# A change to a kernel

A Trainium2 kernel in raw Bass for eight cores. Each change is traced through the code before it is run; then its result is given, and at the end why.

## The inputs

From the reference program:

~~~python
D_MODEL = 1024
BATCH = 1
SEQ = 1024
DEPTH = 1
N_MEM = 256
MLSTM_HEADS = 4
MLSTM_HEAD_DIM = D_MODEL // 8
SB_HEADS = 4
SB_HEAD_DIM = D_MODEL // 16
MEM_HEADS = 4
MEM_HEAD_DIM = D_MODEL // 16
D_MLSTM = MLSTM_HEADS * MLSTM_HEAD_DIM
D_SB = SB_HEADS * SB_HEAD_DIM
D_MEMX = MEM_HEADS * MEM_HEAD_DIM
D_MIX = D_MLSTM + D_SB + D_MEMX
CONV_WIDTH = 4
CHUNK = 128
Q_BLOCK = 128
EPS = 1e-6
SPLIT_SIZES = (D_MLSTM,) * 5 + (MLSTM_HEADS, MLSTM_HEADS) + (D_SB,) * 4 + (D_MEMX,) * 2
D_IN = sum(SPLIT_SIZES)
kernel_name = "hybrid_mlstm_stickbreak_memxattn_layer"
_drawn_inputs = setup_inputs
def setup_inputs(seed: int = 0) -> dict:
    key = jax.random.key(seed)
    ks = jax.random.split(key, 16)
    f32 = jnp.float32
    nrm = lambda k, s: jax.random.normal(k, s, f32)
    return {
        "x": nrm(ks[0], (BATCH, SEQ, D_MODEL)),
        "mem": nrm(ks[1], (BATCH, N_MEM, D_MODEL)),
        "g_pre": 1.0 + 0.05 * nrm(ks[2], (D_MODEL,)),
        "w_in": nrm(ks[3], (D_MODEL, D_IN)) * D_MODEL ** -0.5,
        "conv_w": nrm(ks[4], (CONV_WIDTH, 2 * D_MLSTM)) * CONV_WIDTH ** -0.5,
        "conv_b": 0.01 * nrm(ks[5], (2 * D_MLSTM,)),
        "i_bias": 0.1 * nrm(ks[6], (MLSTM_HEADS,)),
        "f_bias": jnp.linspace(3.0, 6.0, MLSTM_HEADS, dtype=f32) + 0.1 * nrm(ks[7], (MLSTM_HEADS,)),
        "g_mlstm_head": 1.0 + 0.05 * nrm(ks[8], (D_MLSTM,)),
        "g_sb_head": 1.0 + 0.05 * nrm(ks[9], (D_SB,)),
        "g_mem_head": 1.0 + 0.05 * nrm(ks[10], (D_MEMX,)),
        "g_mem": 1.0 + 0.05 * nrm(ks[11], (D_MODEL,)),
        "w_mem_kv": nrm(ks[12], (D_MODEL, 2 * D_MEMX)) * D_MODEL ** -0.5,
        "w_out": nrm(ks[13], (D_MIX, D_MODEL)) * D_MIX ** -0.5,
        "g_post": 1.0 + 0.05 * nrm(ks[14], (D_MODEL,)),
    }
def setup_inputs(seed=0):
    import zlib
    import numpy as np
    out = dict(_drawn_inputs(seed))
    spreads = {}
    factors = {'conv_b': 21.575,
     'i_bias': 200.0,
     'g_mlstm_head': 15.199,
     'g_sb_head': 4.649,
     'g_mem_head': 4.639,
     'g_mem': 3.259}
    for name, (base, spread) in spreads.items():
        noise = np.random.default_rng([zlib.crc32(name.encode()), seed]).standard_normal(out[name].shape)
        drawn = base * np.exp(spread * noise) if base else spread * noise
        out[name] = __import__('jax').numpy.asarray(drawn.astype(out[name].dtype))
    for name, factor in factors.items():
        out[name] = (out[name] * factor).astype(out[name].dtype)
    return out
~~~

## The kernel

This version passes the check below. Parts that the changes do not touch are left out, as marked.

~~~python
from contextlib import ExitStack
import concourse.bass as bass
from concourse import mybir
ALU = mybir.AluOpType
ACT = mybir.ActivationFunctionType
AX_X = mybir.AxisListType.X
F32 = mybir.dt.float32
F32R = mybir.dt.float32r
BF16 = mybir.dt.bfloat16
NCORES = 8
P = 128
S = 1024
D = 1024
KT = D // P
NT = S // P
OWN = NT - 1
PRIOR = S - P
HALF = 512
NM = 256
H = 4
DH = 128
DA = 64
CW = 4
VW = DH + 1
HALO = 4
NQ = P + HALO
EPS = 1e-6
NEG = -1e30
C_QM, C_KM, C_VM, C_OM, C_ZM, C_IF = 0, 512, 1024, 1536, 2048, 2560
C_QS, C_KS, C_VS, C_ZS, C_QC, C_ZC = 2568, 2824, 3080, 3336, 3592, 3848
PT_CW, PT_CB, PT_GPRE, PT_GMEM, PT_GHEAD, N_PT = 0, 32, 40, 48, 56, 64
# ... lines 32 to 40 stand in the diff
             "z_m0": C_ZM, "z_m1": C_ZM + PW}
IN_PANELS = list(PANEL_COL)
# ... lines 43 to 50 stand in the diff
BANK |= {"q_sc": 0, "k_m00": 2, "k_m01": 3, "k_m10": 0, "q_m0": 2, "q_m1": 3, "k_m11": 1}
V_ORDER = [OWN] + list(range(OWN))
BANK |= {f"v_m0_{t}": (n + 2) % 4 for n, t in enumerate(V_ORDER)}
BANK |= {"q_m2": 0, "q_m3": 1, "k_m20": 2, "k_m21": 3, "z_sc": 0, "k_m30": 2, "k_m31": 3}
BANK |= {f"v_m1_{OWN}": 1, "oz0": 0}
BANK |= {f"v_m1_{t}": (1, 2, 3)[t % 3] for t in range(OWN)}
BANK |= {"oz1": 0, "out_b": 3, "out_a": 2}
# ... lines 58 to 64 stand in the diff
PASSES = ((0, 0), (1, 0), (0, 1))
CONV = [("k", 0), ("q", 0), ("q", 1), ("k", 1), ("q", 2), ("q", 3), ("k", 2), ("k", 3)]
ROUNDS = [(0, 1), (2, 3), (4, 5), (6,)]
def hybrid_block(nc, x, x_t, gate_in, mem, mem_t, params, w_in, w_ks, w_vs, w_mem, w_out, g_post, out):
    with ExitStack() as ctx:
        def sem(name):
            return ctx.enter_context(nc.semaphore(name))
        at = {"next": -(-nc.sbuf_base // 64) * 64}
        size = {F32: 4, F32R: 4, BF16: 2}
        def region(nbytes):
            base = at["next"]
            at["next"] = base + -(-nbytes // 64) * 64
            assert at["next"] <= nc.sbuf_top, (at["next"], nc.sbuf_top)
            return {"at": base, "end": at["next"], "base": base}
        def place(reg, name, shape, dt=F32):
            n = size[dt]
            for d in shape[1:]:
                n *= d
            t = nc.alloc_sbuf_tensor_at(name, shape, dt, offset=reg["at"])
            reg["at"] += -(-n // 64) * 64
            assert reg["at"] <= reg["end"], name
            return t
        def again(reg, skip=0):
            return {"at": reg["base"] + skip, "end": reg["end"]}
        PANEL = KT * PW * 4
        r_ht = region(2 * KT * S * 4)
        r_slots = [region(2 * PANEL) for _ in range(3)]
        r_kst, r_t, r_k = region(2 * PANEL), region(2 * KT * VSW * 4), region(H * S * 4)
        r_v = [region(NT * 2 * VW * 4) for _ in range(2)]
        r_bc = region(S * 4)
        r_c = {"at": at["next"], "end": nc.sbuf_top}
        ht = place(r_ht, "ht", [P, 2, KT, S], F32R)
        x_raw = place(again(r_ht, KT * S * 4), "x_raw", [P, KT, S])
        w_hi_of, w_lo_of, w_raw_of = {}, {}, {}
        def panel_at(home, reg, name, width=PW):
            n = KT * width * 4
            w_hi_of[home] = place(again(reg), f"{name}_hi", [P, KT, width], F32R)
            w_lo_of[home] = place(again(reg, n), f"{name}_lo", [P, KT, width], F32R)
            w_raw_of[home] = place(again(reg, n), f"{name}_raw", [P, KT, width])
        for i in range(3):
            panel_at(f"S{i}", r_slots[i], f"w{i}")
# ... lines 106 to 111 stand in the diff
            home = home_of(name)
            if home[0] == "H":
                n = int(home[1])
                return ht[:, i, :, PW * n:PW * n + PW]
            return (w_hi_of, w_lo_of)[i][home][:, :, :]
        def w_raw(name):
            home = home_of(name)
            if home[0] == "H":
                n = int(home[1])
                return x_raw[:, :, PW * n:PW * n + PW]
            return w_raw_of[home][:, :, :]
        mt = place(again(r_kst), "mt", [P, 2, KT, NM], F32R)
        m_raw = place(again(r_kst, KT * NM * 4), "m_raw", [P, KT, NM])
        k_stack = place(again(r_kst), "k_stack", [P, H, S], F32R)
        xr_03 = place(again(r_slots[0]), "xr_03", [P, 4, D])
        q = again(r_t)
        sb_room = [place(q, f"sb_room{i}", [P, S]) for i in range(3)]
        k_m = place(again(r_k), "k_m", [P, H, S])
        xr_45 = place(again(r_k), "xr_45", [P, 2, D])
        k_s = place(again(r_k, 2 * S * 4), "k_s", [P, 2, S])
        ks_low = place(again(r_k, 2 * S * 4), "ks_low", [P, 2, S], F32R)
# ... lines 133 to 138 left out
        v_s = place(again(r_v[1]), "v_s", [P, NT, H * DA])
# ... lines 140 to 175 left out
        q_c = place(q, "q_c", [P, 2, P])
# ... lines 177 to 210 left out
        rso = place(r_c, "rso", [P, 1])
        ps = ctx.enter_context(nc.psum_tensor("ps", [P, 8 * HALF], F32))
        def bank(b, n=HALF, off=0, parts=P):
# ... lines 214 to 220 stand in the diff
        ident_ready, consts_ready, warm_ready = sem("ident_ready"), sem("consts_ready"), sem("warm_ready")
        ks_hi, ks_lo, hi_done, lo_done, m_hi, m_lo = (sem(n) for n in (
            "ks_hi", "ks_lo", "hi_done", "lo_done", "m_hi", "m_lo"))
        sq_act, sq_dve, means_ready, factors_ready, bc_done, bc_ready = (sem(n) for n in (
            "sq_act", "sq_dve", "means_ready", "factors_ready", "bc_done", "bc_ready"))
        norms_ready = sem("norms_ready")
        kc_copied, ks_copied, kc_scaled, ks_scaled, ks_high, ks_lowed = (sem(n) for n in (
            "kc_copied", "ks_copied", "kc_scaled", "ks_scaled", "ks_high", "ks_lowed"))
        ks_moved = [sem(f"ks_moved{h}") for h in range(H)]
        qt_ready, qt_done, q_ready, q_low = sem("qt_ready"), sem("qt_done"), sem("q_ready"), sem("q_low")
        w_hi, w_lo, w_lo_pool = sem("w_hi"), sem("w_lo"), sem("w_lo_pool")
        pj_done = sem("pj_done")
        bank_free = [sem(f"bank_free{b}") for b in range(4)]
        fabs_ready, fsoft, lf_ready, sums_done, gm_ready, gmt_done, mrow_ready = (sem(n) for n in (
            "fabs_ready", "fsoft", "lf_ready", "sums_done", "gm_ready", "gmt_done", "mrow_ready"))
        ct_done, cols_log, cols_ready, dm_masked, d_ready = (sem(n) for n in (
            "ct_done", "cols_log", "cols_ready", "dm_masked", "d_ready"))
        mem_scores_done, mx_ready, p_ready = sem("mem_scores_done"), sem("mx_ready"), sem("p_ready")
        p_turned, pct_ready, mem_sums_done = (sem(n) for n in ("p_turned", "pct_ready", "mem_sums_done"))
        z_done, k_ready, b_ready, a_ready, t_done, t_copied, av_done, os_ready = (sem(n) for n in (
            "z_done", "k_ready", "b_ready", "a_ready", "t_done", "t_copied", "av_done", "os_ready"))
        cv_scaled, cv_first, cv_sum, cv_sig, cv_out = (sem(n) for n in (
            "cv_scaled", "cv_first", "cv_sum", "cv_sig", "cv_out"))
        zsc_sig, y_sc = sem("zsc_sig"), sem("y_sc")
        ones_set = sem("ones_set")
        v_ready = [sem(f"v_ready{p}") for p in range(2)]
        kt_done, kw_ready, kv_done = sem("kt_done"), sem("kw_ready"), sem("kv_done")
        st_done, sd_ready, n_done, ns_first, cst_ready, inter_done, ns_done = (sem(n) for n in (
            "st_done", "sd_ready", "n_done", "ns_first", "cst_ready", "inter_done", "ns_done"))
        oz_sig, z_gated, g_done, y_m = (sem(n) for n in ("oz_sig", "z_gated", "g_done", "y_m"))
        yt_done, yt_high, yt_low = sem("yt_done"), sem("yt_high"), sem("yt_low")
        out_squared, res_ready = sem("out_squared"), sem("res_ready")
        self_act, self_dve, self_pool = sem("self_act"), sem("self_dve"), sem("self_pool")
        class Chain:
            def __init__(self, eng, s):
                self.eng, self.s, self.n = eng, s, 0
            def __call__(self, ins):
                ins.then_inc(self.s, 1)
# ... lines 259 to 277 left out
        def _(sp):
# ... lines 279 to 281 left out
            def panel(name, after=()):
                assert name == PANELS[len(fetched)], name
                before = [n for n in fetched if HOME[n] == HOME[name]]
                fetched.append(name)
                if before and before[-1] in LAST_USE:
                    sp.wait_ge(pj_done, G[LAST_USE[before[-1]]] + 1)
                src = (w_mem[("mem_k", "mem_v").index(name)] if name in ("mem_k", "mem_v") else w_vs if name == "v_s"
                       else w_out[int(name[3])] if name[:3] == "out" else w_in[IN_PANELS.index(name)])
                sp.dma_start(w_raw(name), src).then_inc(s_raw[HOME[name]], 16)
            fetched.append("k_s")
            for n, (k, tok) in enumerate(X_PARTS):
                sp.dma_start(x_raw[:, k, tok], x_t[k][:, tok]).then_inc(s_xt[n], 16)
            panel("mem_k")
            sp.dma_start(m_raw[:, :, :], mem_t).then_inc(s_mt, 16)
            panel("mem_v")
            panel("v_s")
            sp.dma_start(xr_45[:, :, :], x3[:, 4:6, :]).then_inc(s_x[0], 16)
            sp.dma_start(xr_67[:, :, :], x3[:, 6:8, :]).then_inc(s_x[1], 16)
            sp.dma_start(mraw[:, :, :], mem3).then_inc(s_mem, 16)
            sp.wait_ge(pj_done, G["k_s11"] + 1)
# ... lines 302 to 311 stand in the diff
                             head_part(ks_low, h)[:, h // 2, :].bitcast(F32)).then_inc(ks_moved[h], 16)
            panel("q_m0")
            panel("v_m0")
# ... lines 315 to 328 stand in the diff
            sp.dma_start(gpost[:, :], bass.AP(g_post.tensor, 0, [[0, P], [1, D]])).then_inc(s_end, 16)
            panel("out2")
            panel("out3")
            sp.wait_ge(pj_done, G["v_m1_1"] + 1)
            panel("out0")
            sp.wait_ge(pj_done, G["v_m1_3"] + 1)
            panel("out1")
            for half in range(2):
                sp.wait_ge(res_ready, half + 1)
                cs = slice(HALF * half, HALF * half + HALF)
                sp.dma_start(out[:, cs], result[:, cs]).then_inc(s_result, 16)
            sp.wait_ge(s_result, 32)
        @block.gpsimd
        def _(pool):
# ... lines 343 to 363 left out
            for name in LOW_POOL:
                pool.wait_ge(w_hi, SPLIT.index(name) + 1)
                raw, hi, lo = w_raw(name), w_part(name, 0), w_part(name, 1)
                for k in range(0, KT, 2):
                    ks = slice(k, k + 2)
                    ins = pool.tensor_tensor(lo[:, ks, :], raw[:, ks, :], hi[:, ks, :].bitcast(F32), ALU.subtract)
                ins.then_inc(w_lo_pool, 1)
        @block.tensor
        def _(pe):
            htp, mtp = (ht[:, 0], ht[:, 1]), (mt[:, 0], mt[:, 1])
            def wait_high(name):
                pe.wait_ge(w_hi, SPLIT.index(name) + 1)
            def wait_low(name):
                if name in LOW_POOL:
                    pe.wait_ge(w_lo_pool, LOW_POOL.index(name) + 1)
                else:
                    pe.wait_ge(w_lo, SPLIT.index(name) + 1)
            def open_group(name):
                before = [n for n in GROUPS[:G[name]] if BANK[n] == BANK[name]]
# ... lines 383 to 395 stand in the diff
                if first == 0:
# ... lines 397 to 418 stand in the diff
            for _ in range(WARM_UP):
                last = pe.matmul(bank(7, P), ident[:, :], ident[:, :], start=True, stop=True)
            last.then_inc(warm_ready, 1)
            def keys_of(half, a, first, end):
                features(f"k_s{half}{a}", "k_s", a, slice(HALF * half, HALF * half + HALF), first, end)
            def keys_low(n):
                pe.wait_ge(ks_lo, n + 1)
                for half in range(2):
# ... lines 427 to 434 stand in the diff
                        for a in range(2):
                            keys_of(half, a, 2 * k + i, 2 * k + i + 1)
# ... lines 437 to 439 left out
            for half in range(2):
                for a in range(2):
                    keys_of(half, a, LOW + 4, 3 * KT)
            pe.wait_ge(m_lo, KT)
            for n in range(2):
                features(f"mem_k{n}", "mem_k", n, slice(0, NM), src=mtp)
            for t in range(2):
                tokens(f"mem_v{t}", ("mem_v",), t, mtp)
# ... lines 448 to 455 left out
            def gate_sums():
                pe.wait_ge(lf_ready, 1)
                pe.wait_ge(consts_ready, 1)
                pe.matmul(bank(7, OWN * H, H), tri[:, 0, :], lf[:, 0:OWN, :], start=True, stop=False,
                          skip_group_check=True)
                pe.matmul(bank(7, OWN * H), ones[:, :], lf_behind[:, :, :], start=False, stop=False,
                          skip_group_check=True)
                pe.matmul(bank(7, H, NT * H), tri[:, 1, :], lf[:, OWN, :], start=False, stop=True,
                          skip_group_check=True).then_inc(sums_done, 1)
# ... lines 465 to 476 left out
            def maxima_turned():
                pe.wait_ge(gm_ready, 1)
                pe.transpose(bank(7, P, 0, H), gm[:, :], ident[:, :])
                pe.transpose(bank(7, P, P, H), la[:, OWN, :], ident[:, :]).then_inc(gmt_done, 1)
# ... lines 481 to 502 left out
            def sb_turn(h, part):
                pe.wait_ge(a_ready, h + 1)
                if h or part:
                    pe.wait_ge(t_copied, 2 * h + part)
# ... lines 507 to 512 left out
            def sb_values(h):
# ... lines 514 to 519 left out
                last.then_inc(av_done, 1)
            def own_queries(m):
                b, panel, a = open_group(f"q_m{m}"), f"q_m{m // 2}", m % 2
                tok = slice(PRIOR - HALO, S)
# ... lines 524 to 531 left out
                last.then_inc(pj_done, 1)
# ... lines 533 to 558 left out
            def own_scores(p):
                for a in (2 * p, 2 * p + 1):
                    pe.wait_ge(cv_out, max(conv_no("k", a), conv_no("q", a)))
                if p == 0:
                    pe.wait_ge(t_copied, 2 * H)
                else:
                    pe.wait_ge(yt_high, 2)
                    pe.wait_ge(yt_low, 2)
                for n, h in enumerate((2 * p, 2 * p + 1)):
                    last = pe.matmul(bank(6, P, P * n), k_m[:, h, PRIOR:S], q_m[:, h, :], start=True, stop=True)
                last.then_inc(st_done, 1)
# ... lines 570 to 595 left out
            def add_state(p, r):
# ... lines 597 to 601 left out
                for j, t in enumerate(ROUNDS[r]):
                    for i in range(2):
                        last = pe.matmul(bank(5, VW, VW * i), kw[:, r % 2, 2 * j + i, :], v_m[p][:, t, i, :],
                                         start=(t == 0 and i == 0), stop=(t == OWN - 1 and i == 1),
                                         skip_group_check=True)
# ... lines 607 to 619 left out
            def turn_m(p):
# ... lines 621 to 624 left out
                else:
                    pe.wait_ge(sd_ready, 2)
                for n in range(2):
# ... lines 628 to 634 stand in the diff
            key_part(0, 0, 1)
            maxima_turned()
            mem_scores()
# ... lines 638 to 663 left out
            def values(p, t):
                for part in range(3):
                    token_part(f"v_m{p}_{t}", f"v_m{p}", t, part)
# ... lines 667 to 694 left out
            own_scores(0)
            turn_keys(0, 3)
            add_state(0, 2)
            key_part(2, 1, 1)
# ... lines 699 to 712 stand in the diff
            turn_keys(1, 0)
            values(1, 3)
            turn_keys(1, 1)
            add_state(1, 0)
            values(1, 4)
            turn_keys(1, 2)
            add_state(1, 1)
# ... lines 720 to 749 stand in the diff
                    for n, (i, j) in enumerate(PASSES):
                        ins = pe.matmul(bank(BANK["out_a"]), y_part(k, i), htp[j][:, k, 0:HALF],
                                        start=(first and k == ks[0] and n == 0),
                                        stop=(last_of_all and k == ks[-1] and n == 2))
                return ins
# ... lines 755 to 757 left out
            open_group("out_a")
            wait_low("out1")
            output_a(early, True, False)
            open_group("out_b")
            wait_low("out3")
# ... lines 763 to 767 left out
            output_b([2, 3], False, True).then_inc(pj_done, 1)
            output_a([2, 3], False, True).then_inc(pj_done, 1)
        @block.scalar
        def _(act):
            chain = Chain(act, self_act)
# ... lines 773 to 781 stand in the diff
                assert name == SPLIT[len(raised)], name
                raised.append(name)
                act.wait_ge(s_raw[HOME[name]], 16 * sum(HOME[n] == HOME[name] and n != "k_s"
                                                        for n in PANELS[:PANELS.index(name) + 1]))
                func(w_part(name, 0), w_raw(name), ACT.Copy).then_inc(w_hi, 1)
            def x_high(n):
                k, tok = X_PARTS[n]
                act.wait_ge(s_xt[n], 16)
                func(ht[:, 0, k, tok], x_raw[:, k, tok], ACT.Copy, scale=pt[:, PT_GPRE + k:PT_GPRE + k + 1]
                     ).then_inc(hi_done, 1)
            def copy_group(name, dst, n, copied, count):
                act.wait_ge(pj_done, G[name] + 1)
                func(dst, bank(BANK[name], n), ACT.Copy).then_inc(copied, 1)
                act.wait_ge(copied, count)
                act.sem_inc(bank_free[BANK[name]], 1)
            def squares(src, t):
                chain(func(ps[:, 4 * HALF:6 * HALF], src, ACT.Square, accum_out=ssx[:, t:t + 1]))
# ... lines 799 to 814 stand in the diff
                func(mt[:, 0, k, :], m_raw[:, k, :], ACT.Copy, scale=pt[:, PT_GMEM + k:PT_GMEM + k + 1]
                     ).then_inc(m_hi, 1)
            for half in range(2):
                for a in range(2):
                    copy_group(f"k_s{half}{a}", k_s[:, a, HALF * half:HALF * half + HALF], HALF, ks_copied,
                               2 * half + a + 1)
            high("mem_v")
            high("v_s")
            act.wait_ge(s_x[0], 16)
            squares(xr_45[:, 0, :], 4)
            for n in range(2):
                copy_group(f"mem_k{n}", k_c[:, n, :], NM, kc_copied, n + 1)
# ... lines 827 to 830 left out
            for n in range(2):
                copy_group(f"mem_v{n}", v_c[:, n, :], NM, kc_copied, n + 3)
            act.wait_ge(s_x[2], 16)
            squares(xr_03[:, 0, :], 0)
            squares(xr_03[:, 2, :], 2)
            act.wait_ge(means_ready, 1)
# ... lines 837 to 844 stand in the diff
            for h in range(H):
                act.wait_ge(ks_scaled, h // 2 + 1)
                func(head_part(k_stack, h)[:, h, :], head_part(k_s, h)[:, h // 2, :], ACT.Copy).then_inc(ks_high, 1)
# ... lines 848 to 851 left out
            own_rs = rsx[:, OWN:OWN + 1]
            act.wait_ge(pj_done, G["q_sc"] + 1)
            b = BANK["q_sc"]
            for i in range(2):
                func(q_twice[:, :, i, :], bank(b, PW).rearrange("p (h e) -> p h e", h=H), ACT.Copy, scale=own_rs)
            func(sq[:, 0:PW], bank(b, PW, PW), ACT.Copy, scale=own_rs).then_inc(qt_ready, 1)
# ... lines 858 to 861 left out
            func(q_c[:, :, :].rearrange("p m t -> p (m t)"), bank(4, PW), ACT.Copy).then_inc(q_ready, 1)
# ... lines 863 to 875 left out
            def conv_first(kind, a):
                src, first, dst, c = conv_tile(kind, a)
# ... lines 878 to 880 left out
            def conv_sigmoid(kind, a):
                src, first, dst, c = conv_tile(kind, a)
                act.wait_ge(cv_sum, conv_no(kind, a))
                func(src[:, first:], dst, ACT.Sigmoid).then_inc(cv_sig, 1)
            z = ps[:, 4 * HALF:6 * HALF]
            def sb_keep(h):
                act.wait_ge(z_done, h + 1)
                if h >= 2:
                    act.wait_ge(av_done, h - 1)
# ... lines 890 to 894 left out
            def copy_values(p, n, t):
                name = f"v_m{p}_{t}"
                act.wait_ge(pj_done, G[name] + 1)
                func(v_m[p][:, t, :, 0:DH], bank(BANK[name], PW).rearrange("p (h e) -> p h e", h=2), ACT.Copy,
                     scale=rsx[:, t:t + 1]).then_inc(v_ready[p], 1)
                act.wait_ge(v_ready[p], n + 1)
                act.sem_inc(bank_free[BANK[name]], 1)
            def turned_shares(part):
                act.wait_ge(p_turned, part + 1)
                func(pc_t[:, HALF * part:HALF * part + HALF], bank(6), ACT.Copy).then_inc(pct_ready, 1)
# ... lines 905 to 933 left out
            copy_values(0, 0, V_ORDER[0])
            conv_sigmoid("q", 0)
            conv_sigmoid("q", 1)
            copy_values(0, 1, V_ORDER[1])
            high("k_m1")
            for n, t in enumerate(V_ORDER[2:4]):
                copy_values(0, n + 2, t)
            conv_sigmoid("k", 1)
# ... lines 942 to 949 stand in the diff
            conv_first("q", 2)
            conv_first("q", 3)
            conv_sigmoid("q", 2)
            conv_sigmoid("q", 3)
            high("o_m0")
            conv_first("k", 2)
            act.wait_ge(pj_done, G["z_sc"] + 1)
            func(gates[:, HALF:D], bank(BANK["z_sc"]), ACT.Sigmoid, scale=own_rs).then_inc(zsc_sig, 1)
            conv_sigmoid("k", 2)
            high("z_m0")
# ... lines 960 to 966 stand in the diff
                act.wait_ge(pj_done, G[f"oz{p}"] + 1)
                if p:
                    act.wait_ge(z_gated, 1)
# ... lines 970 to 976 stand in the diff
            copy_values(1, 3, V_ORDER[3])
            high("out3")
            copy_values(1, 4, V_ORDER[4])
# ... lines 980 to 987 stand in the diff
            turned_high(3, yt_m[1], PW, 2)
            act.wait_ge(pj_done, G["out_b"] + 1)
            func(bank(4), bank(BANK["out_b"]), ACT.Square, accum_out=sso[:, 0:1]).then_inc(out_squared, 1)
            act.wait_ge(pj_done, G["out_a"] + 1)
            func(bank(5), bank(BANK["out_a"]), ACT.Square, accum_out=sso[:, 1:2]).then_inc(out_squared, 1)
# ... lines 993 to 997 left out
        def _(dve):
# ... lines 999 to 1003 left out
            def x_low(n):
                k, tok = X_PARTS[n]
                dve.wait_ge(hi_done, n + 1)
                dve.scalar_tensor_tensor(out=ht[:, 1, k, tok], in0=x_raw[:, k, tok],
                                         scalar=pt[:, PT_GPRE + k:PT_GPRE + k + 1],
                                         in1=ht[:, 0, k, tok].bitcast(F32), op0=ALU.mult, op1=ALU.subtract
                                         ).then_inc(lo_done, 1)
            lowered = []
            def low(name):
                assert name == SPLIT[len(lowered)], name
                lowered.append(name)
                dve.wait_ge(w_hi, SPLIT.index(name) + 1)
                dve.tensor_tensor(w_part(name, 1), w_raw(name), w_part(name, 0).bitcast(F32), ALU.subtract
                                  ).then_inc(w_lo, 1)
            dve.wait_ge(s_par, 16)
            for n, (k, tok) in enumerate(X_PARTS):
# ... lines 1020 to 1026 stand in the diff
            low("mem_k")
            for k in range(KT):
                dve.wait_ge(m_hi, k + 1)
# ... lines 1030 to 1032 left out
            low("mem_v")
# ... lines 1034 to 1036 left out
            low("v_s")
# ... lines 1038 to 1049 left out
            def low_part_of_keys(h):
                dve.wait_ge(ks_high, h + 1)
                dve.tensor_tensor(head_part(ks_low, h)[:, h // 2, :], head_part(k_s, h)[:, h // 2, :],
                                  head_part(k_stack, h)[:, h, :].bitcast(F32), ALU.subtract).then_inc(ks_lowed, 1)
            def values_scaled(t):
                dve.wait_ge(pj_done, G[f"v_s{t}"] + 1)
                b = BANK[f"v_s{t}"]
                dve.tensor_scalar(gt[:, t, :], bank(b, GW, PW), rsx[:, t:t + 1], None, ALU.mult)
                chain(dve.tensor_scalar(v_s[:, t, :], bank(b, PW), rsx[:, t:t + 1], None, ALU.mult))
                dve.sem_inc(bank_free[b], 1)
            for t in range(4):
# ... lines 1061 to 1069 stand in the diff
                dve.tensor_tensor(k_s[:, m, :], k_s[:, m, :], rs_bc[:, :], ALU.mult).then_inc(ks_scaled, 1)
            values_scaled(6)
            low_part_of_keys(0)
            values_scaled(7)
# ... lines 1074 to 1089 left out
            for h in range(H):
                ins = dve.tensor_tensor_scan(lf_behind[:, ::-1, h], ones[:, 0:OWN], lf[:, OWN - 1::-1, h], 0.0,
                                             ALU.mult, ALU.add)
            ins.then_inc(lf_ready, 1)
# ... lines 1094 to 1106 left out
            dve.tensor_tensor(la[:, OWN, :], la[:, OWN, :], bank(7, H, NT * H), ALU.subtract).then_inc(gm_ready, 1)
# ... lines 1108 to 1127 left out
            dve.tensor_copy(cols[:, NT + 1, :], la[:, OWN, :]).then_inc(cols_log, 1)
            dve.tensor_tensor(dm[:, :, :], bank(7).rearrange("p (h t) -> p h t", h=H),
                              maskd[:, :].unsqueeze(1).broadcast_to([P, H, P]), ALU.add).then_inc(dm_masked, 1)
            def conv_scale(kind, a):
                src = conv_tile(kind, a)[0]
                if kind == "q":
                    b = BANK[f"q_m{a}"]
                    dve.wait_ge(pj_done, G[f"q_m{a}"] + 1)
# ... lines 1136 to 1138 left out
                    dve.tensor_tensor(src, src, rs_bc[:, PRIOR - HALO:S], ALU.mult).then_inc(cv_scaled, 1)
                else:
                    b = BANK[f"k_m{a}0"]
                    dve.wait_ge(pj_done, G[f"k_m{a}1"] + 1)
                    dve.tensor_tensor(src, ps[:, b * HALF:b * HALF + S], rs_bc[:, :], ALU.mult).then_inc(cv_scaled, 1)
# ... lines 1144 to 1146 left out
            def conv_taps(kind, a):
                src, first, dst, c = conv_tile(kind, a)
                width = S if kind == "k" else NQ
                dve.wait_ge(cv_first, conv_no(kind, a))
                for j in (2, 1, 0):
# ... lines 1152 to 1154 left out
                    ins = dve.scalar_tensor_tensor(out=o, in0=src[:, max(first - back, 0):width - back], scalar=w,
# ... lines 1156 to 1158 left out
                ins.then_inc(cv_sum, 1)
            def conv_gate(kind, a):
                src, first, dst, c = conv_tile(kind, a)
                dve.wait_ge(cv_sig, conv_no(kind, a))
                dve.scalar_tensor_tensor(out=dst, in0=dst, scalar=DH ** -0.5 if kind == "k" else 1.0,
                                         in1=src[:, first:], op0=ALU.mult, op1=ALU.mult).then_inc(cv_out, 1)
# ... lines 1165 to 1173 left out
            def sb_turned(h, part):
                dve.wait_ge(t_done, 2 * h + part + 1)
                if part == 0:
                    dve.wait_ge(a_ready, h + 1)
                dve.tensor_copy(share_of(h)[:, HALF * part:HALF * part + HALF], bank(6)).then_inc(t_copied, 1)
# ... lines 1179 to 1208 left out
            dve.wait_ge(av_done, H)
# ... lines 1210 to 1249 left out
            def pair_sums(p):
                hs = slice(2 * p, 2 * p + 2)
                dve.wait_ge(inter_done, p + 1)
                for n in range(2):
                    h = 2 * p + n
                    ins = dve.scalar_tensor_tensor(out=ns[:, h, :], in0=bank(7, VW, VW * n),
                                                   scalar=cols[:, OWN, h:h + 1], in1=ns[:, h, :], op0=ALU.mult,
                                                   op1=ALU.add)
                ins.then_inc(ns_done, 1)
# ... lines 1259 to 1283 left out
            def pair_out(p):
                for n in range(2):
                    h = 2 * p + n
                    ins = dve.scalar_tensor_tensor(out=gates[:, P * h:P * h + P], in0=ns[:, h, 0:DH],
                                                   scalar=cf4[:, h:h + 1], in1=sq[:, P * h:P * h + P], op0=ALU.mult,
                                                   op1=ALU.mult)
                ins.then_inc(y_m, 1)
            def turned_low(n, dst, width, first):
                dve.wait_ge(yt_high, n)
                for m in range(width // P):
                    ins = dve.scalar_tensor_tensor(out=dst[1][:, m, :], in0=bank(6, P, P * m),
                                                   scalar=pt[:, PT_GHEAD + first + m:PT_GHEAD + first + m + 1],
# ... lines 1296 to 1303 stand in the diff
            conv_scale("q", 2)
            conv_scale("q", 3)
            weighted_keys(0, 2)
# ... lines 1307 to 1309 left out
            low("v_m1")
# ... lines 1311 to 1320 left out
            chain(dve.scalar_tensor_tensor(out=gates[:, HALF:D], in0=bank(BANK["z_sc"]), scalar=own_rs,
                                           in1=gates[:, HALF:D], op0=ALU.mult, op1=ALU.mult))
            dve.sem_inc(bank_free[BANK["z_sc"]], 1)
# ... lines 1324 to 1330 left out
                              ).then_inc(y_sc, 1)
            conv_scale("k", 3)
            low("z_m0")
# ... lines 1334 to 1344 stand in the diff
            turned_low(2, yt_m[0], PW, 0)
            weighted_keys(1, 3)
            decayed_scores(1)
# ... lines 1348 to 1353 left out
            turned_low(3, yt_m[1], PW, 2)
# ... lines 1355 to 1366 left out
def kernel(**inputs):
# ... lines 1368 to 1373 left out
    def panels(w, cols, n):
# ... lines 1375 to 1411 left out
~~~

## The check

Each version is built for the chip and then run in the instruction-level simulator with its race detector on. The run must end, and the outputs must be finite and agree with the reference within bounds. A version can fail by a data race, a semaphore race, a deadlock, NaN or inf, wrong values, a read of memory that it has not written, or a refusal by the build. The simulator fills memory that was never written with NaN and refuses most reads of bytes that still belong to an earlier tile.

## Change 1, to the kernel above

~~~diff
--- before.py
+++ after.py
@@ -32,9 +32,9 @@
 PW = 256
 GW = 2 * H
 VSW = PW + GW
-HOME = {"k_s": "S0", "mem_k": "S1", "mem_v": "S2", "v_s": "T", "k_m0": "S1", "q_s": "S2", "q_c": "S0", "q_m0": "S2",
-        "v_m0": "S0", "k_m1": "S1", "q_m1": "S2", "z_c": "K", "z_s": "T", "v_m1": "S0", "o_m0": "S2", "z_m0": "K",
-        "o_m1": "T", "z_m1": "S1", "out2": "S2", "out3": "K", "out0": "H0", "out1": "H1"}
+HOME = {"k_s": "S0", "mem_k": "S1", "mem_v": "S2", "v_s": "T", "k_m0": "S1", "q_c": "S2", "q_s": "S0", "q_m0": "S2",
+        "v_m0": "S0", "k_m1": "S1", "q_m1": "S2", "z_s": "K", "z_c": "T", "v_m1": "S0", "o_m0": "S2", "z_m0": "K",
+        "z_m1": "T", "o_m1": "S1", "out2": "S2", "out3": "K", "out0": "H0", "out1": "H1"}
 PANELS = list(HOME)
 PANEL_COL = {"k_s": C_KS, "q_s": C_QS, "q_c": C_QC, "k_m0": C_KM, "k_m1": C_KM + PW, "q_m0": C_QM, "q_m1": C_QM + PW,
              "z_s": C_ZS, "z_c": C_ZC, "v_m0": C_VM, "v_m1": C_VM + PW, "o_m0": C_OM, "o_m1": C_OM + PW,
@@ -43,8 +43,8 @@
 LAST_USE = {"k_s": "k_s11", "mem_k": "mem_k1", "mem_v": "mem_v1", "v_s": "v_s7", "k_m0": "k_m11", "q_s": "q_sc", "q_c": "q_sc",
             "q_m0": "q_m1", "v_m0": "v_m0_6", "k_m1": "k_m31", "q_m1": "q_m3", "z_s": "z_sc", "z_c": "z_sc",
             "o_m0": "oz0", "z_m0": "oz0"}
-SPLIT = ["mem_k", "mem_v", "v_s", "k_m0", "q_s", "q_c", "q_m0", "v_m0", "k_m1", "q_m1", "z_c", "z_s", "v_m1",
-         "o_m0", "z_m0", "o_m1", "z_m1", "out2", "out3", "out0", "out1"]
+SPLIT = ["mem_k", "mem_v", "v_s", "k_m0", "q_c", "q_s", "q_m0", "v_m0", "k_m1", "q_m1", "z_s", "z_c", "v_m1",
+         "o_m0", "z_m0", "z_m1", "o_m1", "out2", "out3", "out0", "out1"]
 LOW_POOL = ["out2", "out3", "out0", "out1"]
 BANK = {"k_s00": 0, "k_s01": 1, "k_s10": 2, "k_s11": 3, "mem_k0": 0, "mem_k1": 1, "mem_v0": 2, "mem_v1": 3}
 BANK |= {f"v_s{t}": t % 4 for t in range(NT)}
@@ -58,7 +58,8 @@
 GROUPS = list(BANK)
 G = {name: n for n, name in enumerate(GROUPS)}
 X_PARTS = [(0, slice(0, HALF)), (0, slice(HALF, S))] + [(k, slice(0, S)) for k in range(1, KT)]
-WARM_UP = 24
+KS_PARTS = [slice(0, 1), slice(1, 2), slice(2, 4), slice(4, 6), slice(6, 8)]
+WARM_UP = 20
 LOW = 2 * KT
 WEIGHTS_STAY = [(0, i, k) for k in range(KT) for i in range(2)] + [(1, 0, k) for k in range(KT)]
 WEIGHTS_MOVE = [(i, 0, k) for k in range(KT) for i in range(2)] + [(0, 1, k) for k in range(KT)]
@@ -106,6 +107,11 @@
         panel_at("VS", r_t, "wvs", VSW)
         panel_at("T", r_t, "wt")
         panel_at("K", r_kst, "wk")
+        HOMES = ("S0", "S1", "S2", "K", "T")
+        homes = place({"at": r_slots[0]["base"], "end": r_t["end"]}, "homes", [P, len(HOMES), 2, KT, PW], F32R)
+        def two_panels(names, i, k):
+            a, b = (HOMES.index(HOME[n]) for n in names)
+            return homes[:, a:b + 1:b - a, i, k, :]
         def home_of(name):
             return "VS" if name == "v_s" else HOME[name]
         def w_part(name, i):
@@ -214,7 +220,7 @@
             return ps[0:parts, b * HALF + off:b * HALF + off + n]
         s_par, s_gate, s_end, s_result, s_mt, s_mem = (sem(n) for n in (
             "s_par", "s_gate", "s_end", "s_result", "s_mt", "s_mem"))
-        s_ks = [sem(f"s_ks{i}") for i in range(KT // 2)]
+        s_ks = [sem(f"s_ks{i}") for i in range(len(KS_PARTS))]
         s_xt = [sem(f"s_xt{i}") for i in range(KT + 1)]
         s_x = [sem(f"s_x{i}") for i in range(3)]
         s_raw = {home: sem(f"s_raw_{home}") for home in ("S0", "S1", "S2", "T", "K", "H0", "H1", "H2")}
@@ -302,10 +308,10 @@
             sp.dma_start(xr_03[:, :, :], x3[:, 0:4, :]).then_inc(s_x[2], 16)
             sp.dma_start(gate_par[:, :], gate_in).then_inc(s_gate, 16)
             panel("k_m0")
-            panel("q_s")
+            panel("q_c")
             sp.wait_ge(sq_act, 5)
             sp.wait_ge(sq_dve, 5)
-            panel("q_c")
+            panel("q_s")
             for h in range(H):
                 sp.wait_ge(ks_lowed, h + 1)
                 sp.dma_start(head_part(k_stack, h + 1)[:, h, :].bitcast(F32),
@@ -315,14 +321,14 @@
             panel("k_m1")
             panel("q_m1")
             sp.wait_ge(z_done, H)
+            panel("z_s")
+            sp.wait_ge(av_done, H)
             panel("z_c")
-            sp.wait_ge(av_done, H)
-            panel("z_s")
             panel("v_m1")
             panel("o_m0")
             panel("z_m0")
+            panel("z_m1")
             panel("o_m1")
-            panel("z_m1")
             sp.wait_ge(kv_done, len(ROUNDS))
             sp.wait_ge(n_done, 1)
             sp.dma_start(x_own[:, :], x[PRIOR:S, :]).then_inc(s_end, 16)
@@ -383,13 +389,14 @@
                 if before:
                     pe.wait_ge(*release_of(before[-1]))
                 return BANK[name]
-            def product(dst, stat, move, passes, panel, first=0, end=3 * KT):
+            def product(dst, stat, move, passes, panels, first=0, end=3 * KT):
                 for n in range(first, end):
                     i, j, k = passes[n]
-                    if n == 0 and panel != "k_s":
-                        wait_high(panel)
-                    if n == LOW and panel != "k_s":
-                        wait_low(panel)
+                    for panel in panels:
+                        if n == 0 and panel != "k_s":
+                            wait_high(panel)
+                        if n == LOW and panel != "k_s":
+                            wait_low(panel)
                     last = pe.matmul(dst, stat(i, k), move(j, k), start=(n == 0), stop=(n == 3 * KT - 1))
                 return last
             def features(name, panel, a, tok, first=0, end=3 * KT, src=htp):
@@ -397,22 +404,27 @@
                     open_group(name)
                 last = product(bank(BANK[name], tok.stop - tok.start),
                                lambda i, k: w_part(panel, i)[:, k, P * a:P * a + P],
-                               lambda j, k: src[j][:, k, tok], WEIGHTS_STAY, panel, first, end)
+                               lambda j, k: src[j][:, k, tok], WEIGHTS_STAY, (panel,), first, end)
                 if end == 3 * KT:
                     last.then_inc(pj_done, 1)
                 return last
             def tokens(name, panels, t, src=htp):
                 open_group(name)
-                for a, panel in enumerate(panels):
-                    n = VSW if panel == "v_s" else PW
-                    last = product(bank(BANK[name], n, PW * a), lambda i, k: src[i][:, k, P * t:P * t + P],
-                                   lambda j, k: w_part(panel, j)[:, k, 0:n], WEIGHTS_MOVE, panel)
-                last.then_inc(pj_done, 1)
+                n = VSW if panels == ("v_s",) else PW
+                product(bank(BANK[name], n), lambda i, k: src[i][:, k, P * t:P * t + P],
+                        lambda j, k: w_part(panels[0], j)[:, k, 0:n], WEIGHTS_MOVE, panels).then_inc(pj_done, 1)
+            def own_tokens(name, panels, first=0, end=3 * KT):
+                if first == 0:
+                    open_group(name)
+                last = product(bank(BANK[name]).rearrange("p (a n) -> p a n", a=2), lambda i, k: htp[i][:, k, PRIOR:S],
+                               lambda j, k: two_panels(panels, j, k), WEIGHTS_MOVE, panels, first, end)
+                if end == 3 * KT:
+                    last.then_inc(pj_done, 1)
             def token_part(name, panel, t, part):
                 if part == 0:
                     open_group(name)
                 last = product(bank(BANK[name], PW), lambda i, k: htp[i][:, k, P * t:P * t + P],
-                               lambda j, k: w_part(panel, j)[:, k, :], WEIGHTS_MOVE, panel, KT * part, KT * part + KT)
+                               lambda j, k: w_part(panel, j)[:, k, :], WEIGHTS_MOVE, (panel,), KT * part, KT * part + KT)
                 if part == 2:
                     last.then_inc(pj_done, 1)
             pe.wait_ge(ident_ready, 1)
@@ -427,8 +439,7 @@
                     for a in range(2):
                         keys_of(half, a, LOW + 2 * n, LOW + 2 * n + 2)
             for k in range(KT):
-                if k % 2 == 0:
-                    pe.wait_ge(ks_hi, k // 2 + 1)
+                pe.wait_ge(ks_hi, 1 + max(n for n, ks in enumerate(KS_PARTS) if ks.start <= k))
                 for i, ready in enumerate((hi_done, lo_done)):
                     for half in range(2):
                         pe.wait_ge(ready, k + 2 if k else half + 1)
@@ -628,7 +639,7 @@
                     c = P * (2 * p + n)
                     last = pe.transpose(bank(6, P, P * n), gates[:, c:c + P], ident[:, :])
                 last.then_inc(yt_done, 1)
-            tokens("q_sc", ("q_s", "q_c"), OWN)
+            own_tokens("q_sc", ("q_s", "q_c"))
             key_part(0, 0, 0)
             gate_sums()
             queries_turned()
@@ -699,14 +710,14 @@
             own_values(0)
             add_state(0, 3)
             key_part(2, 1, 2)
-            tokens("z_sc", ("z_s", "z_c"), OWN)
+            own_tokens("z_sc", ("z_s", "z_c"))
             inter(0)
             for half in range(2):
                 for part in range(3):
                     key_part(3, half, part)
             values(1, OWN)
             turn_sc()
-            tokens("oz0", ("o_m0", "z_m0"), OWN)
+            own_tokens("oz0", ("o_m0", "z_m0"))
             values(1, 0)
             values(1, 1)
             values(1, 2)
@@ -720,30 +731,25 @@
             turn_m(0)
             values(1, 5)
             turn_keys(1, 3)
+            own_scores(1)
+            token_part("v_m1_6", "v_m1", 6, 0)
             add_state(1, 2)
-            own_scores(1)
-            values(1, 6)
-            open_group("oz1")
-            tokens_of = lambda a, panel, first, end: product(
-                bank(BANK["oz1"], PW, PW * a), lambda i, k: htp[i][:, k, PRIOR:S],
-                lambda j, k: w_part(panel, j)[:, k, :], WEIGHTS_MOVE, panel, first, end)
-            tokens_of(0, "o_m1", 0, KT)
+            token_part("v_m1_6", "v_m1", 6, 1)
+            token_part("v_m1_6", "v_m1", 6, 2)
+            own_tokens("oz1", ("o_m1", "z_m1"), 0, KT)
             add_state(1, 3)
             own_values(1)
-            tokens_of(0, "o_m1", KT, LOW)
+            own_tokens("oz1", ("o_m1", "z_m1"), KT, LOW)
             inter(1)
-            tokens_of(0, "o_m1", LOW, 3 * KT)
-            tokens_of(1, "z_m1", 0, 3 * KT).then_inc(pj_done, 1)
+            own_tokens("oz1", ("o_m1", "z_m1"), LOW)
             def y_part(k, i):
                 return yt_sc[i][:, k - H, :] if k >= H else yt_m[k // 2][i][:, k % 2, :]
             def output_b(ks, first, last_of_all):
                 for k in ks:
                     for n, (i, j) in enumerate(PASSES):
-                        for a, panel in enumerate(("out2", "out3")):
-                            ins = pe.matmul(bank(BANK["out_b"], PW, PW * a), y_part(k, i), w_part(panel, j)[:, k, :],
-                                            start=(first and k == ks[0] and n == 0 and a == 0),
-                                            stop=(last_of_all and k == ks[-1] and n == 2 and a == 1),
-                                            skip_group_check=True)
+                        ins = pe.matmul(bank(BANK["out_b"]).rearrange("p (a n) -> p a n", a=2), y_part(k, i),
+                                        two_panels(("out2", "out3"), j, k), start=(first and k == ks[0] and n == 0),
+                                        stop=(last_of_all and k == ks[-1] and n == 2))
                 return ins
             def output_a(ks, first, last_of_all):
                 for k in ks:
@@ -773,9 +779,9 @@
             def func(dst, src, f, **kwargs):
                 return act.activation(dst, src, f, **kwargs)
             act.dma_start(pt[:, :], params).then_inc(s_par, 16)
-            for n in range(KT // 2):
-                ks = slice(2 * n, 2 * n + 2)
-                act.dma_start(w_raw("k_s")[:, ks, :], w_ks[n]).then_inc(s_ks[n], 16)
+            for n, ks in enumerate(KS_PARTS):
+                src = w_ks[ks.start // 2][:, ks.start % 2:ks.start % 2 + ks.stop - ks.start, :]
+                act.dma_start(w_raw("k_s")[:, ks, :], src).then_inc(s_ks[n], 16)
             act.preload_act_table_set("natural_log_exp_and_others")
             raised = []
             def high(name):
@@ -799,16 +805,18 @@
                 act.sem_inc(sq_act, 1)
             def keys_high(n):
                 act.wait_ge(s_ks[n], 16)
-                ks = slice(2 * n, 2 * n + 2)
+                ks = KS_PARTS[n]
                 func(w_part("k_s", 0)[:, ks, :], w_raw("k_s")[:, ks, :], ACT.Copy).then_inc(ks_hi, 1)
             keys_high(0)
             act.wait_ge(s_par, 16)
-            for n in range(3):
-                x_high(n)
-            for n in range(1, KT // 2):
+            x_high(0)
+            x_high(1)
+            keys_high(1)
+            x_high(2)
+            for n in range(2, len(KS_PARTS)):
                 keys_high(n)
-                x_high(2 * n + 1)
-                x_high(2 * n + 2)
+                x_high(2 * n - 1)
+                x_high(2 * n)
             high("mem_k")
             act.wait_ge(s_mt, 16)
             for k in range(KT):
@@ -837,8 +845,8 @@
             chain(func(rsx[:, :], rsx[:, :], ACT.Ln))
             func(rsx[:, :], rsx[:, :], ACT.Exp, scale=-0.5).then_inc(factors_ready, 1)
             high("k_m0")
+            high("q_c")
             high("q_s")
-            high("q_c")
             act.wait_ge(bc_done, 1)
             func(rs_bc[:, :], ps[:, 4 * HALF:6 * HALF], ACT.Copy).then_inc(bc_ready, 1)
             func(rm_bc[:, :], bank(6, NM), ACT.Copy).then_inc(bc_ready, 1)
@@ -942,8 +950,8 @@
             high("q_m1")
             for n, t in enumerate(V_ORDER[4:6]):
                 copy_values(0, n + 4, t)
+            high("z_s")
             high("z_c")
-            high("z_s")
             for n, t in enumerate(V_ORDER[6:]):
                 copy_values(0, n + 6, t)
             high("v_m1")
@@ -960,7 +968,7 @@
             norm_factors(1, slice(0, 2 * H + 2))
             act.preload_act_table_set("sigmoid_and_others")
             conv_first("k", 3)
-            high("o_m1")
+            high("z_m1")
             copy_values(1, 0, V_ORDER[0])
             turned_high(1, yt_sc, HALF, H)
             def gate_sigmoid(p):
@@ -970,7 +978,7 @@
                 func(og[:, :], bank(BANK[f"oz{p}"]), ACT.Sigmoid, scale=own_rs).then_inc(oz_sig, 1)
             conv_sigmoid("k", 3)
             gate_sigmoid(0)
-            high("z_m1")
+            high("o_m1")
             copy_values(1, 1, V_ORDER[1])
             high("out2")
             copy_values(1, 2, V_ORDER[2])
@@ -980,8 +988,8 @@
             high("out0")
             copy_values(1, 5, V_ORDER[5])
             turned_high(2, yt_m[0], PW, 0)
+            copy_values(1, 6, V_ORDER[6])
             high("out1")
-            copy_values(1, 6, V_ORDER[6])
             copy_values(1, 7, V_ORDER[7])
             gate_sigmoid(1)
             norm_factors(2, slice(2 * H + 2, 3 * H))
@@ -1020,7 +1028,7 @@
                 x_low(n)
                 if k and k % 2 == 0 or k == KT - 1:
                     m = k // 2 - 1 if k < KT - 1 else k // 2
-                    dve.wait_ge(ks_hi, m + 1)
+                    dve.wait_ge(ks_hi, m + 2)
                     ks = slice(2 * m, 2 * m + 2)
                     dve.tensor_tensor(w_part("k_s", 1)[:, ks, :], w_raw("k_s")[:, ks, :],
                                       w_part("k_s", 0)[:, ks, :].bitcast(F32), ALU.subtract).then_inc(ks_lo, 1)
@@ -1061,9 +1069,9 @@
                 values_scaled(t)
             low("k_m0")
             values_scaled(4)
+            low("q_c")
+            values_scaled(5)
             low("q_s")
-            values_scaled(5)
-            low("q_c")
             dve.wait_ge(bc_ready, 1)
             dve.wait_ge(ks_copied, 4)
             for m in range(2):
@@ -1296,8 +1304,8 @@
                                                    in1=dst[0][:, m, :].bitcast(F32), op0=ALU.mult, op1=ALU.subtract)
                 ins.then_inc(yt_low, 1)
             low("q_m1")
+            low("z_s")
             low("z_c")
-            low("z_s")
             dve.wait_ge(cols_ready, 1)
             weighted_keys(0, 0)
             weighted_keys(0, 1)
@@ -1334,11 +1342,11 @@
             conv_taps("k", 3)
             turned_low(1, yt_sc, HALF, H)
             conv_gate("k", 3)
-            low("o_m1")
+            low("z_m1")
             gate_pair(0)
             pair_factors(0)
             pair_out(0)
-            low("z_m1")
+            low("o_m1")
             weighted_keys(1, 0)
             weighted_keys(1, 1)
             weighted_keys(1, 2)
~~~

### Trace

1. The hunks in order.
 - HOME: q_c to S2, q_s to S0, z_s to K, z_c to T, z_m1 to T, o_m1 to S1. Fetch order follows; SPLIT is reordered likewise.
 - `KS_PARTS` has five slices; WARM_UP goes from 24 to 20.
 - New tensor `homes`, F32R [P, 5, 2, 8, 256], over the slots, r_kst and r_t; `two_panels` slices it.
 - `s_ks` has five semaphores.
 - SP panel order changes.
 - `product` takes several panels; `own_tokens` writes 512 columns with one matmul per pass. It serves q_sc, z_sc, oz0 and oz1, and `output_b` takes the same form.
 - PE waits on `ks_hi` by part.
 - PE tail: own_scores(1), a third of v_m1_6, add_state(1,2), the rest of v_m1_6, then oz1.
 - ACT: five k_s DMAs, new high order, copy_values(1,6) ahead of high("out1"). DVE: `ks_hi` m+2, new low order.

2. Does `homes` lie on the panels? PANEL is 8·256·4 = 8192, so each slot and r_kst take 16384 bytes. They are allocated in the order slots, r_kst, r_t, all multiples of 64. Offsets are S0 0, S1 16384, S2 32768, K 49152, T 65536. `homes` is 5·16384 = 81920 bytes; the span ends at 65536 + 2·8·264·4 = 82432. It fits. Inside a home, hi is at 0 and lo at 8192, equal to the i stride. The v_s panel has width 264 but is never read through `homes`.

3. The slices `a:b + 1:b - a`: q_s/q_c 0:3:2 gives 0,2. z_s/z_c 3:5:1 gives 3,4. o_m0/z_m0 2:4:1 gives 2,3. o_m1/z_m1 1:5:3 gives 1,4. out2/out3 gives 2,3. Each has two entries with the first name first, so column halves stay as the readers expect: q_s under `bank(b, PW)` and q_c in the second half. The largest step is 3·4096 = 12288 elements, below the 32768 at which the Trainium skill's SBUF page says the step field fails. Dim 0 remains the partition.

4. Matmul legality. Moving data is [128, 2, 256] = 512 columns, output one full bank of 2 KiB. The Trainium skill's TensorE page allows 128×512 moving and one bank of output. F32R with 512 columns is already used by `features`.

5. Bytes under another name: who writes what `homes` reads? ACT `high` writes w_hi under F32R and `low` (DVE) or the Pool loop writes w_lo. `product` loops `for panel in panels`, so n == 0 waits high on both and n == LOW = 16 waits low on both. WEIGHTS_MOVE entries 0..15 have j = 0 and 16..23 have j = 1. In oz1 the calls are 0..8, 8..16, 16..24, so the low waits fall in the third. For out2/out3, `wait_low("out3")` is printed before out_b's products; Pool handled out2 earlier, and its low waits for w_hi. Lines 763 to 767 are left out.

6. Does the sparse S1/T read of oz1 clash with out2 and out3 arriving in S2 and K? The read names only entries 1 and 4. Exact footprints are needed from the detector; the passing code already loads out0 into tokens 0..255 of `ht` while later token blocks of the same rows are read.

7. Fetch order against asserts. SP prints k_m0, q_c, q_s, q_m0, v_m0, ..., k_m1, q_m1, z_s, z_c, v_m1, o_m0, z_m0, z_m1, o_m1, and later out2, out3, out0, out1. That equals PANELS. ACT and DVE orders equal SPLIT where printed.

8. Refills. q_c into S2 waits mem_v1. q_s into S0 waits k_s11 and stands after `sq_act` 5 and `sq_dve` 5, which protect xr_03 in S0; that is the panel needing them. q_m0 into S2 and v_m0 into S0 wait q_sc. z_s into K stands after `z_done` H, when k_stack has been read. z_c into T stands after `av_done` H, when sb_room is finished with. z_m0 into K and z_m1 into T wait z_sc. o_m1 into S1 waits k_m31. out2 and out3 wait oz0. s_raw counts: q_c needs 32 on S2, q_s 16 on S0 (k_s excluded), z_s 16 on K, z_c 32 on T, z_m1 48 on T. Refills of one home are separated by a product that consumed the former panel, so no two DMAs mix on one count.

9. k_s parts. Sources: w_ks[0][:,0:1], w_ks[0][:,1:2], then w_ks[1], [2], [3] whole. PE waits for k=0: 1, k=1: 2, k=2,3: 3, k=6,7: 5. DVE at k=2 has m=0 and waits 2, covering k 0 and 1 before overwriting raw; k=4 waits 3; k=7 has m=3 and waits 5. Each covers its slice. ACT x_high runs 0, 1, then 2, then 3,4 / 5,6 / 7,8: nine parts in order. PE at k=1 needs hi_done 3, given by x_high(2) after keys_high(1). No loop of waits.

10. Does moving own_scores(1) deadlock? It waits yt_high 2 and yt_low 2. ACT reaches turned_high(2) after copy_values(1,5), which is t=4, already issued on PE; turn_m(0) also precedes. DVE reaches turned_low(2) after weighted_keys(1,2), whose turns come from turn_keys(1,2), and slot 2%2 = 0 was freed by add_state(1,0). Nothing there needs add_state(1,2). Bank 6 is released by those same two waits, so the write is ordered after both readers.

11. v_m1_6 part 0 opens bank 1, last used by v_m1_3, copied by copy_values(1,4), which ACT does before. Then add_state(1,2) writes bank 5, so its flags cannot touch bank 1. It uses t=4,5; t=5 is copy index 6, whose product values(1,5) precedes. Moving that copy ahead of high("out1") only brings it forward. add_state(1,3) needs t=6, index 7, after part 2; ACT's high("out1") ahead of it waits on the DMA behind v_m1_3, done long before. pj_done order stays v_m1_6, oz1, out_b, out_a. Lines 597 to 601, holding add_state's waits, are left out.

12. Flags. `own_tokens` sets start once at n = 0 over the full bank; before, a second start in bank oz1 began the z half. Now every column is set first at n = 0 and added to later. In `output_b`, start is at the first k and n = 0, stop at the last; output_a is in bank 2, out_b in bank 3. The Trainium skill's PSUM page clears only the bank written.

13. `tokens` keeps n = 264 for v_s and 256 for mem_v with one-name tuples; `features` and `token_part` pass one-name tuples. The 20 warm matmuls still end with `last.then_inc(warm_ready, 1)`.

14. Weighing: no fault is found. The riskiest new access is the strided `homes` read across separately named panels. It is closed by the contiguous region order and by the two-panel wait loop in `product`. What remains open is the builder's handling of the aliased F32R tensor, and the hidden lines. The forecast is that the version passes.

Verdict before the run: it passes the check (chance of passing: 87 in 100).

### Result

The version read memory that it had not written, or went out of bounds.

~~~text
RuntimeError: Attempt to read data for sbuf tensor homes_69 (id: 26) accessed memory that's potentially conflicting with
  - w0_hi_51 (line 84, 
~~~

## Trying a fix

The message, cut after its first entry, refuses a read through `homes` (homes_69, id 26) of bytes still belonging to `w0_hi` (w0_hi_51); line 84 goes with `w0_hi`. ACT's `high("q_s")` writes S0's high half through `w_part`, hence as `w0_hi`. The matmul of `own_tokens("q_sc", ...)` then reads it through `two_panels`, an alias allocated at the same offset but never written. Equal addresses and semaphore order do not transfer ownership. The change's `homes[:, a:b + 1:b - a, i, k, :]` set this off. Writers and readers need one tensor. Making `w_part` return `homes` views for S0, S1, S2, K and T supplies it for ACT, DVE, Pool and PE together, including `z_sc`, `oz0`, `oz1` and `output_b`, and keeps the joined matmuls.

~~~diff
--- before.py
+++ after.py
@@ -120,4 +120,6 @@
                 n = int(home[1])
                 return ht[:, i, :, PW * n:PW * n + PW]
+            if home in HOMES:
+                return homes[:, HOMES.index(home), i, :, :]
             return (w_hi_of, w_lo_of)[i][home][:, :, :]
         def w_raw(name):
~~~

High and low parts are now written and read as `homes`, at unchanged addresses; `VS` and the `H` homes keep their tensors. Raw panels still overlay only the low halves. The new risk is that a strided `homes` read is judged by its whole span, crossing raw bytes of `out2` or `out3`; the passing kernel's row-strided `x_raw` reads between `ht` bytes speak against that. A hidden race in the reordered tail remains possible. A pass is likely. Chance of passing: 82 in 100.

The patched version passed the check.

The run confirms that `w_part` returning `homes` views satisfies the check with the joined matmuls kept; no hunk was tested alone, and the patched version was not run on a chip. Addresses, instruction order and waits stay as they were, so the patch only quiets the check. It gives up no overlap and no part of the change. The separate hi and lo tensors of the five homes stay placed, unused by the printed code.

## Why change 1 failed

The rule comes from the stated check: the simulator refuses most reads of bytes that still belong to another tensor, whatever the addresses and waits. Before the change, `w_part` served weight writers and readers alike, which protected these lines.

The reads of `own_tokens` stand behind `wait_high` and `wait_low`; those of `output_b` follow the printed `wait_low("out3")`, though lines 763 to 767 just after it are left out. By the printed code only the checker objects.

The trace in hindsight. Step 5 stopped short. It asked "who writes what `homes` reads?", answered that ACT `high` "writes w_hi under F32R" and `low` writes w_lo, and then closed on the high and low waits. Those waits settle order, not which tensor owns the bytes. Its own answer named a different tensor from the reader's.

Step 2 established that the addresses coincide, which exposes the read to the checker and is not a reason for legality. Step 6 asked only about the footprints of entries 1 and 4, although q_sc comes earlier. Its comparison with `ht` bears on footprints only and does not reach the question of ownership: the matmuls read `ht` bytes that were last written through `ht`. Step 14 said that the access was closed by the "contiguous region order", while calling the builder's handling of the same alias open. The access was not closed, and the forecast of a pass was wrong. The patched version keeps the offsets, slices, `s_raw` counts and `KS_PARTS` that the trace counted, and it passed.

To carry over. When a change adds a tensor over existing allocations and reads through it, check that the last write of every byte it reads goes through that same tensor. Matching offsets and semaphore waits alone do not satisfy this simulator.
